# Ordering of the router's logit bank between TensorE and VectorE in the split (early/late) routing phase

A Trainium2 kernel in raw Bass, reviewed for correctness before it was run.

## The reference

~~~python
import jax, jax.numpy as jnp
from jax import lax
import numpy as np
D_MODEL = 1024
BATCH = 1
SEQ = 512
DEPTH = 2
DEC_BATCH = 8
DEC_SEQ = 8
PAST_LEN = 4096
PAGE_SIZE = 128
D_MIX = D_MODEL
LRU_WIDTH = D_MIX // 4
LRU_BLOCKS = 4
LRU_BLOCK_W = LRU_WIDTH // LRU_BLOCKS
LRU_CONV_W = 4
LRU_C = 8.0
SC_WIDTH = D_MIX // 4
SC_CONV_W = 3
MLA_HEADS = 8
QK_NOPE = 64
QK_ROPE = 32
V_HEAD = (D_MIX - LRU_WIDTH - SC_WIDTH) // MLA_HEADS
Q_LORA = 256
KV_LORA = 128
ROPE_THETA = 10000.0
Q_BLOCK = 128
SM_SCALE = (QK_NOPE + QK_ROPE) ** -0.5
N_IN = 2 * LRU_WIDTH + 3 * SC_WIDTH + Q_LORA + KV_LORA + QK_ROPE
N_GROUPS = 4
EXPERTS_PER_GROUP = 4
N_EXPERTS = N_GROUPS * EXPERTS_PER_GROUP
TOP_K = 2
D_FF_EXPERT = D_MODEL // 4
ALPHA = (2 * DEPTH) ** 0.25
BETA = (8 * DEPTH) ** -0.25
LN_EPS = 1e-5
RMS_EPS = 1e-6
kernel_name = "hymba_rglru_sconv_mla_hmoe_step"
def layer_norm(x, g, b):
    xf = x.astype(jnp.float32)
    mu = jnp.mean(xf, axis=-1, keepdims=True)
    var = jnp.mean(jnp.square(xf - mu), axis=-1, keepdims=True)
    return ((xf - mu) * lax.rsqrt(var + LN_EPS) * g + b).astype(x.dtype)
def rms_norm(x, g):
    xf = x.astype(jnp.float32)
    return (xf * lax.rsqrt(jnp.mean(jnp.square(xf), axis=-1, keepdims=True) + RMS_EPS) * g).astype(x.dtype)
def rope(x, pos):
    half = x.shape[-1] // 2
    freqs = ROPE_THETA ** (-jnp.arange(half, dtype=jnp.float32) / half)
    ang = pos.astype(jnp.float32)[:, None] * freqs[None, :]
    cos = jnp.cos(ang)[None, :, None, :]
    sin = jnp.sin(ang)[None, :, None, :]
    x1 = x[..., :half].astype(jnp.float32)
    x2 = x[..., half:].astype(jnp.float32)
    return jnp.concatenate([x1 * cos - x2 * sin, x1 * sin + x2 * cos], axis=-1).astype(x.dtype)
def causal_dwconv(u, prev, w, b):
    width = w.shape[0]
    t = u.shape[1]
    full = jnp.concatenate([prev.astype(u.dtype), u], axis=1)
    out = sum(full[:, k:k + t] * w[k] for k in range(width))
    if b is not None:
        out = out + b
    return out, full[:, t:]
def block_diag(x, w, b):
    bsz, t, _ = x.shape
    xb = x.reshape(bsz, t, LRU_BLOCKS, LRU_BLOCK_W)
    return jnp.einsum('btnc,ncd->btnd', xb, w).reshape(bsz, t, LRU_WIDTH) + b
def _lin_combine(c1, c2):
    a1, b1 = c1
    a2, b2 = c2
    return a1 * a2, a2 * b1 + b2
def rglru(x, h0, gxw, gxb, gaw, gab, lam):
    i_gate = jax.nn.sigmoid(block_diag(x, gxw, gxb).astype(jnp.float32))
    r_gate = jax.nn.sigmoid(block_diag(x, gaw, gab).astype(jnp.float32))
    log_a = -LRU_C * r_gate * jax.nn.softplus(-lam.astype(jnp.float32))
    a = jnp.exp(log_a)
    mult = jnp.sqrt(-jnp.expm1(2.0 * log_a))
    b = mult * i_gate * x.astype(jnp.float32)
    b = jnp.concatenate([b[:, :1] + a[:, :1] * h0.astype(jnp.float32)[:, None, :], b[:, 1:]], axis=1)
    _, h = lax.associative_scan(_lin_combine, (a, b), axis=1)
    return h.astype(x.dtype), h[:, -1].astype(x.dtype)
def mla_attend(q_lat, q_rope, ckv, kr, q_pos, k_pos):
    s = (jnp.einsum('bqhr,bkr->bhqk', q_lat, ckv)
         + jnp.einsum('bqhp,bkp->bhqk', q_rope, kr)).astype(jnp.float32) * SM_SCALE
    s = jnp.where(k_pos[None, None, None, :] <= q_pos[None, None, :, None], s, -jnp.inf)
    p = jax.nn.softmax(s, axis=-1).astype(ckv.dtype)
    return jnp.einsum('bhqk,bkr->bqhr', p, ckv)
def causal_block_attend(q_lat, q_rope, ckv, kr, pos):
    bsz, t, h, r = q_lat.shape
    qb = min(Q_BLOCK, t)
    nb = t // qb
    q_b = q_lat.reshape(bsz, nb, qb, h, r).swapaxes(0, 1)
    r_b = q_rope.reshape(bsz, nb, qb, h, QK_ROPE).swapaxes(0, 1)
    p_b = pos.reshape(nb, qb)
    o = lax.map(lambda a: mla_attend(a[0], a[1], ckv, kr, a[2], pos), (q_b, r_b, p_b))
    return o.swapaxes(0, 1).reshape(bsz, t, h, r)
def hybrid_mixer(x, pos, past_ckv, past_kr, h0, conv_a_prev, conv_b_prev,
                 w_in, lru_conv_w, lru_conv_b, gxw, gxb, gaw, gab, lam, sc_conv_w,
                 q_norm_g, kv_norm_g, w_uq, w_uk, w_uv, w_out):
    bsz, t, _ = x.shape
    proj = jnp.einsum('btd,dn->btn', x, w_in)
    idx = [int(v) for v in np.cumsum([LRU_WIDTH, LRU_WIDTH, SC_WIDTH, SC_WIDTH, SC_WIDTH, Q_LORA, KV_LORA])]
    xa, ga, gb, gc, ub, cq, ckv, kr = jnp.split(proj, idx, axis=-1)
    xa, conv_a_new = causal_dwconv(xa, conv_a_prev, lru_conv_w, lru_conv_b)
    ya, h_last = rglru(xa, h0, gxw, gxb, gaw, gab, lam)
    ya = ya * jax.nn.gelu(ga)
    z = gc * ub
    zc, conv_b_new = causal_dwconv(z, conv_b_prev, sc_conv_w, None)
    yb = gb * zc
    q = jnp.einsum('btq,qn->btn', rms_norm(cq, q_norm_g), w_uq).reshape(bsz, t, MLA_HEADS, QK_NOPE + QK_ROPE)
    q_nope = q[..., :QK_NOPE]
    q_rope = rope(q[..., QK_NOPE:], pos)
    ckv = rms_norm(ckv, kv_norm_g)
    kr = rope(kr[:, :, None, :], pos)[:, :, 0, :]
    q_lat = jnp.einsum('bthn,rhn->bthr', q_nope, w_uk)
    if past_ckv is None:
        o_lat = causal_block_attend(q_lat, q_rope, ckv, kr, pos)
    else:
        keys_ckv = jnp.concatenate([past_ckv, ckv], axis=1)
        keys_kr = jnp.concatenate([past_kr, kr], axis=1)
        k_pos = jnp.arange(keys_ckv.shape[1], dtype=jnp.int32)
        o_lat = mla_attend(q_lat, q_rope, keys_ckv, keys_kr, pos, k_pos)
    yc = jnp.einsum('bthr,rhv->bthv', o_lat, w_uv).reshape(bsz, t, MLA_HEADS * V_HEAD)
    y = jnp.einsum('btm,md->btd', jnp.concatenate([ya, yb, yc], axis=-1), w_out)
    return y, ckv, kr, h_last, conv_a_new, conv_b_new
def hier_moe(x, rg_w, rg_b, re_w, re_b, w_gate, w_up, w_down):
    bsz, t, d = x.shape
    xt = x.reshape(bsz * t, d)
    p_group = jax.nn.softmax((xt @ rg_w + rg_b).astype(jnp.float32), axis=-1)
    g_idx = jnp.argmax(p_group, axis=-1)
    g_prob = jnp.max(p_group, axis=-1)
    logits_e = (xt @ re_w + re_b).astype(jnp.float32).reshape(-1, N_GROUPS, EXPERTS_PER_GROUP)
    logits_in = jnp.take_along_axis(logits_e, g_idx[:, None, None], axis=1)[:, 0]
    p_in = jax.nn.softmax(logits_in, axis=-1)
    top_p, top_i = lax.top_k(p_in, TOP_K)
    weights = top_p / jnp.sum(top_p, axis=-1, keepdims=True) * g_prob[:, None]
    expert_id = g_idx[:, None] * EXPERTS_PER_GROUP + top_i
    combine = jnp.sum(jax.nn.one_hot(expert_id, N_EXPERTS, dtype=jnp.float32) * weights[..., None],
                      axis=1).astype(x.dtype)
    h = jax.nn.silu(jnp.einsum('td,edf->tef', xt, w_gate)) * jnp.einsum('td,edf->tef', xt, w_up)
    y = jnp.einsum('tef,efd->td', h * combine[:, :, None], w_down)
    return y.reshape(bsz, t, d)
def setup_inputs(seed: int = 0) -> dict:
    key = jax.random.key(seed)
    ks = iter(jax.random.split(key, 48))
    def nrm(shape, scale):
        return scale * jax.random.normal(next(ks), shape, jnp.float32)
    n_pages = PAST_LEN // PAGE_SIZE
    n_used = DEC_BATCH * n_pages
    n_pool = n_used + max(1, n_used // 4)
    page_table = jax.random.permutation(next(ks), n_pool)[:n_used].reshape(DEC_BATCH, n_pages).astype(jnp.int32)
    u = jax.random.uniform(next(ks), (DEPTH, LRU_WIDTH), jnp.float32, 0.9, 0.999)
    a0 = u ** (1.0 / LRU_C)
    lru_lambda = jnp.log(a0) - jnp.log1p(-a0)
    return {
        'x_prompt': nrm((BATCH, SEQ, D_MODEL), 1.0),
        'x_sample': nrm((DEC_BATCH, DEC_SEQ, D_MODEL), 1.0),
        'cache_ckv': nrm((DEPTH, n_pool, PAGE_SIZE, KV_LORA), 1.0),
        'cache_krope': nrm((DEPTH, n_pool, PAGE_SIZE, QK_ROPE), 1.0),
        'state_lru_h': nrm((DEPTH, DEC_BATCH, LRU_WIDTH), 0.5),
        'state_lru_conv': nrm((DEPTH, DEC_BATCH, LRU_CONV_W - 1, LRU_WIDTH), 1.0),
        'state_sconv': nrm((DEPTH, DEC_BATCH, SC_CONV_W - 1, SC_WIDTH), 1.0),
        'page_table': page_table,
        'w_in': nrm((DEPTH, D_MODEL, N_IN), D_MODEL ** -0.5),
        'lru_conv_w': nrm((DEPTH, LRU_CONV_W, LRU_WIDTH), LRU_CONV_W ** -0.5),
        'lru_conv_b': nrm((DEPTH, LRU_WIDTH), 0.02),
        'lru_gate_x_w': nrm((DEPTH, LRU_BLOCKS, LRU_BLOCK_W, LRU_BLOCK_W), LRU_BLOCK_W ** -0.5),
        'lru_gate_x_b': nrm((DEPTH, LRU_WIDTH), 0.02),
        'lru_gate_a_w': nrm((DEPTH, LRU_BLOCKS, LRU_BLOCK_W, LRU_BLOCK_W), LRU_BLOCK_W ** -0.5),
        'lru_gate_a_b': nrm((DEPTH, LRU_WIDTH), 0.02),
        'lru_lambda': lru_lambda,
        'sc_conv_w': nrm((DEPTH, SC_CONV_W, SC_WIDTH), SC_CONV_W ** -0.5),
        'q_norm_g': 1.0 + nrm((DEPTH, Q_LORA), 0.02),
        'kv_norm_g': 1.0 + nrm((DEPTH, KV_LORA), 0.02),
        'w_uq': nrm((DEPTH, Q_LORA, MLA_HEADS * (QK_NOPE + QK_ROPE)), Q_LORA ** -0.5),
        'w_uk': nrm((DEPTH, KV_LORA, MLA_HEADS, QK_NOPE), KV_LORA ** -0.5),
        'w_uv': nrm((DEPTH, KV_LORA, MLA_HEADS, V_HEAD), BETA * KV_LORA ** -0.5),
        'w_out': nrm((DEPTH, D_MIX, D_MODEL), BETA * D_MIX ** -0.5),
        'ln_mix_g': 1.0 + nrm((DEPTH, D_MODEL), 0.02),
        'ln_mix_b': nrm((DEPTH, D_MODEL), 0.02),
        'router_group_w': nrm((DEPTH, D_MODEL, N_GROUPS), D_MODEL ** -0.5),
        'router_group_b': nrm((DEPTH, N_GROUPS), 0.01),
        'router_expert_w': nrm((DEPTH, D_MODEL, N_EXPERTS), D_MODEL ** -0.5),
        'router_expert_b': nrm((DEPTH, N_EXPERTS), 0.01),
        'w_gate': nrm((DEPTH, N_EXPERTS, D_MODEL, D_FF_EXPERT), D_MODEL ** -0.5),
        'w_up': nrm((DEPTH, N_EXPERTS, D_MODEL, D_FF_EXPERT), D_MODEL ** -0.5),
        'w_down': nrm((DEPTH, N_EXPERTS, D_FF_EXPERT, D_MODEL), BETA * D_FF_EXPERT ** -0.5),
        'ln_ffn_g': 1.0 + nrm((DEPTH, D_MODEL), 0.02),
        'ln_ffn_b': nrm((DEPTH, D_MODEL), 0.02),
    }
def reference(x_prompt, x_sample, cache_ckv, cache_krope, state_lru_h, state_lru_conv, state_sconv, page_table,
              w_in, lru_conv_w, lru_conv_b, lru_gate_x_w, lru_gate_x_b, lru_gate_a_w, lru_gate_a_b, lru_lambda,
              sc_conv_w, q_norm_g, kv_norm_g, w_uq, w_uk, w_uv, w_out, ln_mix_g, ln_mix_b,
              router_group_w, router_group_b, router_expert_w, router_expert_b, w_gate, w_up, w_down,
              ln_ffn_g, ln_ffn_b):
    b_p, s_p, _ = x_prompt.shape
    b_s, s_s, _ = x_sample.shape
    past_len = page_table.shape[1] * cache_ckv.shape[2]
    pos_p = jnp.arange(s_p, dtype=jnp.int32)
    pos_s = past_len + jnp.arange(s_s, dtype=jnp.int32)
    xp, xs = x_prompt, x_sample
    ckv_p_l, kr_p_l, h_p_l, ca_p_l, cb_p_l = [], [], [], [], []
    ckv_s_l, kr_s_l, h_s_l, ca_s_l, cb_s_l = [], [], [], [], []
    for l in range(DEPTH):
        mix_w = (w_in[l], lru_conv_w[l], lru_conv_b[l], lru_gate_x_w[l], lru_gate_x_b[l],
                 lru_gate_a_w[l], lru_gate_a_b[l], lru_lambda[l], sc_conv_w[l],
                 q_norm_g[l], kv_norm_g[l], w_uq[l], w_uk[l], w_uv[l], w_out[l])
        moe_w = (router_group_w[l], router_group_b[l], router_expert_w[l], router_expert_b[l],
                 w_gate[l], w_up[l], w_down[l])
        h0_p = jnp.zeros((b_p, LRU_WIDTH), xp.dtype)
        ca0_p = jnp.zeros((b_p, LRU_CONV_W - 1, LRU_WIDTH), xp.dtype)
        cb0_p = jnp.zeros((b_p, SC_CONV_W - 1, SC_WIDTH), xp.dtype)
        yp, ckv_p, kr_p, h_p, ca_p, cb_p = hybrid_mixer(xp, pos_p, None, None, h0_p, ca0_p, cb0_p, *mix_w)
        past_ckv = cache_ckv[l][page_table].reshape(b_s, past_len, KV_LORA)
        past_kr = cache_krope[l][page_table].reshape(b_s, past_len, QK_ROPE)
        ys, ckv_s, kr_s, h_s, ca_s, cb_s = hybrid_mixer(xs, pos_s, past_ckv, past_kr, state_lru_h[l],
                                                        state_lru_conv[l], state_sconv[l], *mix_w)
        xp = layer_norm(ALPHA * xp + yp, ln_mix_g[l], ln_mix_b[l])
        xs = layer_norm(ALPHA * xs + ys, ln_mix_g[l], ln_mix_b[l])
        xp = layer_norm(ALPHA * xp + hier_moe(xp, *moe_w), ln_ffn_g[l], ln_ffn_b[l])
        xs = layer_norm(ALPHA * xs + hier_moe(xs, *moe_w), ln_ffn_g[l], ln_ffn_b[l])
        ckv_p_l.append(ckv_p); kr_p_l.append(kr_p); h_p_l.append(h_p); ca_p_l.append(ca_p); cb_p_l.append(cb_p)
        ckv_s_l.append(ckv_s); kr_s_l.append(kr_s); h_s_l.append(h_s); ca_s_l.append(ca_s); cb_s_l.append(cb_s)
    return (xp, xs,
            jnp.stack(ckv_p_l), jnp.stack(kr_p_l), jnp.stack(h_p_l), jnp.stack(ca_p_l), jnp.stack(cb_p_l),
            jnp.stack(ckv_s_l), jnp.stack(kr_s_l), jnp.stack(h_s_l), jnp.stack(ca_s_l), jnp.stack(cb_s_l))
_drawn_inputs = setup_inputs
def setup_inputs(seed=0):
    import zlib
    import numpy as np
    out = dict(_drawn_inputs(seed))
    spreads = {}
    factors = {'cache_ckv': 5.986,
     'cache_krope': 8.0,
     'lru_gate_x_b': 8.0,
     'lru_gate_a_b': 8.0,
     'q_norm_g': 8.0,
     'kv_norm_g': 2.869,
     'router_group_b': 6.62,
     'router_expert_b': 8.0}
    for name, (base, spread) in spreads.items():
        noise = np.random.default_rng([zlib.crc32(name.encode()), seed]).standard_normal(out[name].shape)
        drawn = base * np.exp(spread * noise) if base else spread * noise
        out[name] = __import__('jax').numpy.asarray(drawn.astype(out[name].dtype))
    for name, factor in factors.items():
        out[name] = (out[name] * factor).astype(out[name].dtype)
    return out
~~~

## The kernel before

This version failed with a data race:

~~~text
PsumBankConflict: PSUM bank conflict (core 0): DVE READ(PS) and the earlier PE WRITE(PS) both use PSUM bank 3, partitions 0-31, and nothing orders them: the earlier instruction is PE instruction #1509 and engine DVE is only synchronized with PE instructions through #1486. Two engines may not access one 2048-byte PSUM bank within the same 32-partition quadrant at the same time, reads included and whether or not their bytes overlap (here partitions 0-127 on PE and 0-127 on DVE): the bank is one single-ported RAM per partition and the hardware does not arbitrate. On trn2 the NEFF runs to completion and NRT reports TRAINIUM_NC_ERROR_TYPE_PSUM_COLLISION (NRT_EXEC_COMPLETED_WITH_ERR, code 1004), a colliding read can return corrupted data and a colliding Activation or DVE write is mostly dropped; measured for every pairing of a PE write, an Activation read or write and a DVE read or write in one block, clean across quadrants and across banks. Order the two with a semaphore wait, or put them on different banks. (neuron-cc's scheduler fences such pairs, in a pass concourse does not run; Tile serializes the accesses to each PSUM bank.)
Prior Instruction I-4346 :  PE Matmult out=[dt.float32@PS_set+1600:[[4096, 128], [1, 20]]] in=[dt.float32@wr_set+60:[[160, 128], [1, 20]], dt.float32@xt_mem_set+1984:[[4608, 128], [1, 128]]] start_tensor_calc=False stop_tensor_calc=False tile_size=(128, 128) tile_position=(0, 0) 
[cut]
~~~

Parts that the change does not touch are left out, as marked.

~~~python
from contextlib import ExitStack
import numpy as np
import concourse.bass as bass
from concourse import mybir
F32 = mybir.dt.float32
I32 = mybir.dt.int32
ALU = mybir.AluOpType
ACT = mybir.ActivationFunctionType
AX = mybir.AxisListType.X
P = 128
D = 1024
DEPTH = 2
SEQ = 512
NB = 8
NS = 8
NTOK = SEQ + NB * NS
TILES = 5
HALF = NTOK // 2
KC = D // P
W = 256
NH, NOPE, ROPE, VH = 8, 64, 32, 64
QK = NOPE + ROPE
QL, R = 256, 128
PAST, PAGE = 4096, 128
KEYS_ROW = 8
ROWS_PAGE = PAGE // KEYS_ROW
PAGES_CH = P // ROWS_PAGE
CHUNKS = PAST // PAGE // PAGES_CH
NE, FF = 16, 256
C = 128
SCALE = QK ** -0.5
ALPHA = (2 * DEPTH) ** 0.25
LN_EPS, RMS_EPS = 1e-5, 1e-6
MORE = (NTOK - 1) // C
ORDER = [0, 1, 2, 4, 3]
EARLY = 3
OVER = 2 * NTOK // (C + 1)
SLOTS = (NE + OVER) * C
NEG = -1e30
LA = 3 + SEQ + NB * (3 + NS)
LZ = 2 + SEQ + NB * (2 + NS)
LP = 604
P_CW, P_CB, P_GXB, P_GAB, P_LAM, P_SW, P_QG, P_H0, P_CS, P_SS = 0, 4, 5, 6, 7, 8, 11, 12, 20, 44
NPAR = 60
ST_H, ST_C, ST_S, NST = 0, 9, 36, 54
C_ID, C_TRI, C_ONE, C_MASK, C_NEW, C_CS, C_SEL, C_P16, C_LIM, C_PRI, C_EC, C_GAP, C_IOTA, NCONST = np.cumsum(
    [0, 128, 128, 128, 512, 256, 160, 8, 1, 4, 16, 16, 16, 16]).tolist()
RING = 6
SLAB = KC * W
FIRST_E = 12
LOADS = [10, 9, 9, 9, 10, 10]
PAIRS, HALVES = NB // 2, NB
KROW = KEYS_ROW * (R + ROPE)
KBLK = (R + ROPE) // 32
CK = 2 * KEYS_ROW
KVS, KVS_RING = 13, 9
KV_USES = 4 * HALVES
# ... lines 58 to 79 left out
def build(nc, a, o):
    ctx = ExitStack()
    with ctx:
        def sb(name, shape, dt=F32):
            return ctx.enter_context(nc.sbuf_tensor(name, shape, dt))
        lasting = {}
        for name in ["x_loaded", "table_loaded", "const_loaded", "xs_zeroed", "zero_ready",
                     "dve_start", "layer_end", "layer_go"]:
            lasting[name] = ctx.enter_context(nc.semaphore(name))
# ... lines 89 to 91 left out
        ring_loaded = [ctx.enter_context(nc.semaphore(f"ring_loaded{i}")) for i in range(RING)]
        kv_loaded = [ctx.enter_context(nc.semaphore(f"kv_loaded{i}")) for i in range(KVS)]
        scattered = ctx.enter_context(nc.semaphore("scattered"))
        scattered2 = ctx.enter_context(nc.semaphore("scattered2"))
        g_loaded = [ctx.enter_context(nc.semaphore(f"g_loaded{i}")) for i in range(4)]
        per_layer = []
        def sem(name):
            s = ctx.enter_context(nc.semaphore(name))
# ... lines 100 to 132 left out
        x1_made, x1_taken = sem("x1_made"), sem("x1_taken")
        rt_made, lg_ready, re_ready = sem("rt_made"), sem("lg_ready"), sem("re_ready")
        m_ready, pos_made, early_ready, slots_ready = sem("m_ready"), sem("pos_made"), sem("early_ready"), sem("slots_ready")
        xe_loaded = [sem("xe_loaded0"), sem("xe_loaded1")]
        xet_made, xet_act, xet_dve = sem("xet_made"), sem("xet_act"), sem("xet_dve")
# ... lines 138 to 146 left out
        X = sb("X", [P, TILES, D])
# ... lines 148 to 150 left out
        CKV = sb("CKV", [P, TILES, R])
        KR = sb("KR", [P, TILES, ROPE])
        CKT = sb("CKT", [P, NTOK])
        KRT = sb("KRT", [ROPE, NTOK])
# ... lines 155 to 169 left out
        PN = sb("PN", [P, PAIRS * 64])
# ... lines 171 to 176 left out
        PS = ctx.enter_context(nc.psum_tensor("PS", [P, 8, 512], F32))
# ... lines 178 to 180 left out
        PD = xt_mem[:, 0:2048]
        PTD = xt_mem[:, 2048:4096].rearrange("p (m n) -> p m n", m=4)
        OL = xt_mem[:, NH * SEQ:KC * NTOK]
# ... lines 184 to 187 left out
        PTN = gatew[:, :, :, :].rearrange("p a b c -> p (a b c)")[0:64, :]
# ... lines 189 to 209 left out
        PT = v3(take(TILES * 416), TILES)
        cqT = v3(take(2 * NTOK), 2)
        Q = v3(take(2 * 768), 2)
        at[0] = 0
        KT = v3(take(NH * SEQ)[0:QK, :], NH)
        V = v3(take(4 * NH * VH), 4)
        lru_at = at[0]
        xa_pad, z_pad, XC, SI, SR, A, U = (v3(take(2 * LP), 2) for _ in range(7))
        ZC = U
        rope_tmp = v3(take(4 * 640), 4)
        junk = take(QL)
        ST = v3(take(2 * NST), 2)
# ... lines 222 to 229 left out
        KTD = take(2 * 2 * CK * (R + ROPE)).rearrange("p (h c n) -> p h c n", h=2, c=2)
# ... lines 231 to 234 left out
        OLT = arena[:, 4096:4608].rearrange("p (h t) -> p h t", h=NH)
# ... lines 236 to 240 left out
        VV = v3(take(2 * D), 2)
        xe_at = at[0]
        XE = v3(take(2 * D), 2)
        XET = take(2 * D).rearrange("p (b k n) -> p b k n", b=2, k=KC)
        SG = v3(take(2 * 2 * C), 2)
        HT = take(2 * 2 * C).rearrange("p (b k n) -> p b k n", b=2, k=2)
        YE = v3(take(2 * D), 2)
        g_at = at[0]
        take(4 * D)
        G = [v3(arena[:, at_:at_ + 2 * D], 2) for at_ in (g_at, g_at + 2 * D, xe_at, xe_at + 2 * D)]
# ... lines 251 to 257 left out
        GE, EL, EQ, POSF, DG = r5(4), r5(NE), r5(NE), r5(NE), r5(5)
        MM = r_take(3 * TILES * NE).rearrange("p (k t e) -> p k t e", k=3, t=TILES)
        GEA = v3(r_take(EARLY * NE), EARLY)
        PICK = r_take(2 * TILES * NE)
        SC = v3(r_take(8 * TILES), 8)
        SL = v3(r_take(2 * TILES), 2)
        OTC = v3(r_take(NE * MORE), NE)
        OT, INC, OB, CUM = r_take(NE + 1), r_take(NE + 1), r_take(NE), r_take(NE)
        OVF = r_take(1 + OVER)[0:1, :]
        OVT = PICK[0:1, 0:OVER * NE].rearrange("p (i e) -> p i e", i=OVER)
        SSQ, RST = small[:, 0:10], small[:, 10:20]
        sp8, lam_t = small[:, 20:22], small[:, 22:26]
        MX, NM = small[:, 26:29], small[:, 29:32]
        MC, RS = small[0:64, 32:33], small[0:64, 33:34]
        BN = sb("BN", [P, 2, 16])
        LSUM = sb("LSUM", [P, 4, NH])
        RL = sb("RL", [P, 4, NH])
        eps = sb("eps", [P, 3])
        HS = sb("HS", [P, 2, NB])
        xs = nc.dram_tensor("xs", (SLOTS, D), F32, kind="Internal").ap()
        ys = nc.dram_tensor("ys", (SLOTS, D), F32, kind="Internal").ap()
# ... lines 279 to 451 left out
        def _(pool):
            pool.memset(zero[:, :], 0.0).then_inc(zero_ready, 1)
            with pool.Fori(0, DEPTH) as l:
# ... lines 455 to 472 left out
                def scatter(idx, p, k, signal, **limit):
                    t = ORDER[p]
                    pool.indirect_dma_start(out=xs, out_offset=bass.IndirectOffsetOnAxis(ap=idx[0:rows(t), k, p:p + 1], axis=0),
                                            in_=X[0:rows(t), t, :], in_offset=None, **limit).then_inc(signal, 16)
                pool.wait_ge(early_ready, 1)
                pool.wait_ge(xs_zeroed, 32)
                pool.wait_ge(x_ready, EARLY)
# ... lines 480 to 723 left out
        def _(dve):
# ... lines 725 to 733 left out
            with dve.Fori(0, DEPTH) as l:
# ... lines 735 to 953 left out
                                             op0=ALU.mult, op1=ALU.add).then_inc(o1_taken, 1)
                dve.wait_ge(pv_made, 4 * NH)
                dve.wait_ge(ot_made, 4)
                for u in range(6):
                    turn_k(u)
                for n in range(HALVES):
                    max_d(n)
                    if n == 0:
                        max_new()
                    if n % 2 == 1:
                        smallest(n // 2)
                    for u in range(4 * n + 6, min(4 * n + 8, KV_USES)):
                        turn_k(u)
                    if n % 2 == 0 and n >= 2:
                        combine(n // 2 - 1)
                    for u in range(4 * n + 8, min(4 * n + 10, KV_USES)):
                        turn_k(u)
                combine(PAIRS - 1)
                dve.wait_ge(olt_made, 1)
                for q in range(2):
                    dve.tensor_copy(OLT.rearrange("p h (j q s) -> p j q h s", j=NB // 2, q=2)[:, :, q],
                                    PS[:, 4, :].rearrange("p (j q h s) -> p j q h s", j=NB // 2, q=2, h=NH)[:, :, q]
                                    ).then_inc(olt_taken, 1)
                def stats(p):
                    r = rows(ORDER[p])
                    v, bn = VV[0:r, p % 2, :], BN[0:r, p % 2, :]
                    own(dve.bn_stats(bn[:, 0:6], v[:, 0:512]))
                    own.link(dve.bn_stats(bn[:, 6:12], v[:, 512:1024]))
                    dve.bn_aggr(bn[:, 12:14], bn[:, 0:12]).then_inc(var_ready, 1)
                def inverse(n, p):
                    bn = BN[0:rows(ORDER[p]), p % 2, :]
                    dve.wait_ge(std_ready, n * TILES + p + 1)
                    own(dve.reciprocal(bn[:, 15:16], bn[:, 14:15]))
                def gain(p):
                    t = ORDER[p]
                    r = rows(t)
                    v, bn = VV[0:r, p % 2, :], BN[0:r, p % 2, :]
                    own.link(dve.scalar_tensor_tensor(out=v, in0=v, scalar=bn[:, 12:13], in1=ln_rows[0:r, 0, :], op0=ALU.subtract, op1=ALU.mult))
                    dve.scalar_tensor_tensor(out=X[0:r, t, :], in0=v, scalar=bn[:, 15:16], in1=ln_rows[0:r, 1, :], op0=ALU.mult, op1=ALU.add
                                             ).then_inc(x_ready, 1)
                def residual(p):
                    t = ORDER[p]
                    r = rows(t)
                    dve.wait_ge(y_made, p + 1)
                    if p >= 2:
                        dve.wait_ge(x_ready, p - 1)
                    if t == 4:
                        for q in range(2):
                            ins = dve.scalar_tensor_tensor(out=VV[0:64, p % 2, 512 * q:512 * q + 512], in0=X[0:64, 4, 512 * q:512 * q + 512], scalar=ALPHA,
                                                           in1=PS[64 * q:64 * q + 64, 2, :], op0=ALU.mult, op1=ALU.add)
                        ins.then_inc(y_taken, 1)
                    else:
                        b = 2 * (t % 2) if p < EARLY else 0
                        dve.scalar_tensor_tensor(out=VV[0:r, p % 2, :], in0=X[0:r, t, :], scalar=ALPHA,
                                                 in1=PS[0:r, b:b + 2, :].rearrange("p a b -> p (a b)"),
                                                 op0=ALU.mult, op1=ALU.add).then_inc(y_taken, 1)
                    dve.wait_ge(y_taken, p + 1)
                    stats(p)
                dve.wait_ge(ln_loaded, 16)
                own(dve.memset(OT[:, 0:1], 0.0))
                def norm_mix(p):
                    residual(p)
                    inverse(0, p)
                    gain(p)
                norm_mix(0)
                norm_mix(1)
                dve.wait_ge(yc_made, 1)
                dve.tensor_copy(catT[64:P, 4:8, SEQ:NTOK], v3(PS[0:64, 6, 0:256], 4)).then_inc(yc_dve, 1)
                norm_mix(2)
                norm_mix(3)
                def over16(ap, n):
                    return ap.unsqueeze(2).to_broadcast([P, n, NE])
                def each(ap, n):
                    return ap.unsqueeze(1).to_broadcast([P, n, ap.shape[1]])
                def route(p0, p1):
                    n = p1 - p0
                    lg = v3(PS[:, 3, 32 * p0:32 * p1], n)
                    lg_g, lg_e = lg[:, :, 0:4], lg[:, :, 4:20].rearrange("p t (g e) -> p t g e", g=4)
                    ge, el, eq = GE[:, p0:p1, :], EL[:, p0:p1, :], EQ[:, p0:p1, :]
                    g_max, g_top, m1, t1, m2, t2 = (SC[:, k, p0:p1] for k in range(6))
                    own.link(dve.tensor_reduce(g_max, lg_g, AX, ALU.max))
                    own.link(dve.tensor_tensor(ge, lg_g, g_max.unsqueeze(2).to_broadcast([P, n, 4]), ALU.is_equal))
                    own.link(dve.tensor_tensor(ge, ge, each(pri[:, 0:4], n), ALU.mult))
                    own.link(dve.tensor_reduce(g_top, ge, AX, ALU.max))
                    own.link(dve.tensor_tensor(ge, ge, g_top.unsqueeze(2).to_broadcast([P, n, 4]), ALU.subtract))
                    own.link(dve.scalar_tensor_tensor(out=el.rearrange("p t (g e) -> p t g e", g=4), in0=ge.unsqueeze(3).to_broadcast([P, n, 4, 4]),
                                                      scalar=-NEG, in1=lg_e, op0=ALU.mult, op1=ALU.add))
                    for k, (m, top) in enumerate([(m1, t1), (m2, t2)]):
                        mm = MM[:, k, p0:p1, :]
                        own.link(dve.tensor_reduce(m, el, AX, ALU.max))
                        own.link(dve.tensor_tensor(eq, el, over16(m, n), ALU.is_equal))
                        own.link(dve.tensor_tensor(eq, eq, each(pri, n), ALU.mult))
                        own.link(dve.tensor_reduce(top, eq, AX, ALU.max))
                        own.link(dve.tensor_tensor(mm, eq, over16(top, n), ALU.is_equal))
                        if k == 0:
                            own.link(dve.scalar_tensor_tensor(out=el, in0=mm, scalar=NEG, in1=el, op0=ALU.mult, op1=ALU.add))
                    dve.tensor_tensor(MM[:, 2, p0:p1, :], MM[:, 0, p0:p1, :], MM[:, 1, p0:p1, :], ALU.add).then_inc(m_ready, 1)
                    own(dve.tensor_tensor(DG[:, p0:p1, 0:4], lg_g, g_max.unsqueeze(2).to_broadcast([P, n, 4]), ALU.subtract))
                    own(dve.tensor_tensor(DG[:, p0:p1, 4], m2, m1, ALU.subtract))
                def pick(dst, places, p0, p1):
                    n = p1 - p0
                    both = PICK[:, 0:2 * n * NE].rearrange("p (k t e) -> p k t e", k=2, t=n)
                    own.link(dve.tensor_tensor(both, MM[:, 0:2, p0:p1, :], places.unsqueeze(1).to_broadcast([P, 2, n, NE]), ALU.mult))
                    own.link(dve.tensor_reduce(SL[:, :, p0:p1], both, AX, ALU.add))
                    return dve.tensor_copy(dst, SL[:, :, p0:p1])
                route(0, EARLY)
                dve.wait_ge(m_ready, 1)
                own.link(dve.tensor_tensor(CUM, MM[:, 2, 0, :], MM[:, 2, 1, :], ALU.add))
                own(dve.tensor_tensor(CUM, CUM, MM[:, 2, 2, :], ALU.add))
                posf, eq = POSF[:, 0:EARLY, :], EQ[:, 0:EARLY, :]
                pos = v3(PS[:, 2, 0:EARLY * NE], EARLY)
                dve.wait_ge(pos_made, 1)
                own(dve.tensor_tensor(posf, pos, each(first_slot, EARLY), ALU.add))
                own.link(dve.tensor_scalar(GEA, pos, float(C), None, ALU.is_ge))
                own.link(dve.scalar_tensor_tensor(out=eq, in0=GEA, scalar=1e6, in1=posf, op0=ALU.mult, op1=ALU.add))
                pick(slot_a[:, :, :], eq, 0, EARLY).then_inc(early_ready, 1)
                norm_mix(4)
                dve.wait_ge(rt_made, 2)
                route(EARLY, TILES)
                dve.sem_inc(lg_ready, 1)
                own.settle()
                n = TILES - EARLY
                posf, eq = POSF[:, EARLY:TILES, :], EQ[:, EARLY:TILES, :]
                pos = v3(PS[:, 2, 64:64 + n * NE], n)
                dve.wait_ge(pos_made, 2)
                own(dve.tensor_tensor(posf, pos, each(first_slot, n), ALU.add))
                own.link(dve.tensor_tensor(OTC, PS[:, 2, 128:128 + NE].unsqueeze(2).to_broadcast([P, NE, MORE]), each(limits, NE), ALU.is_gt))
                own.link(dve.tensor_reduce(OT[:, 1:NE + 1], OTC, AX, ALU.add))
                own.link(dve.tensor_tensor_scan(INC, ones[:, 0:NE + 1], OT, 0.0, ALU.mult, ALU.add))
                own.link(dve.scalar_tensor_tensor(out=OB, in0=INC[:, 0:NE], scalar=float(C), in1=gap, op0=ALU.mult, op1=ALU.add))
                own.link(dve.scalar_tensor_tensor(out=eq, in0=pos, scalar=float(C), in1=each(OB, n), op0=ALU.is_ge, op1=ALU.mult))
                own.link(dve.tensor_tensor(posf, posf, eq, ALU.add))
                pick(slot_i[:, :, EARLY:TILES], posf, EARLY, TILES).then_inc(slots_ready, 1)
                posf, eq = POSF[:, 0:EARLY, :], EQ[:, 0:EARLY, :]
                own.link(dve.tensor_tensor(eq, GEA, each(OB, EARLY), ALU.mult))
                own.link(dve.tensor_tensor(posf, posf, eq, ALU.add))
                own(pick(slot_i[:, :, 0:EARLY], posf, 0, EARLY))
                own.link(dve.tensor_scalar(GEA, GEA, -1e6, 1e6, ALU.mult, ALU.add))
                own.link(dve.tensor_tensor(posf, posf, GEA, ALU.add))
                own(pick(slot_b[:, :, :], posf, 0, EARLY))
                own.settle()
                own.link(dve.tensor_tensor(OVT, INC[0:1, 1:NE + 1].unsqueeze(1).to_broadcast([1, OVER, NE]),
                                           iota.unsqueeze(2).to_broadcast([1, OVER, NE]), ALU.is_le))
                own.link(dve.tensor_reduce(OVF[:, 1:1 + OVER], OVT, AX, ALU.add))
                own.link(dve.tensor_scalar(OVF[:, 1:1 + OVER], OVF[:, 1:1 + OVER], float(NE - 1), None, ALU.min))
                own.link(dve.tensor_copy(OVF[:, 0:1], INC[0:1, NE:NE + 1]))
                dve.tensor_copy(over_i[:, :], OVF).then_inc(slots_ready, 1)
                dve.wait_ge(re_ready, 1)
                g_sum, w_all = SC[:, 6, :], SC[:, 7, :]
                own.link(dve.tensor_reduce(g_sum, DG[:, :, 0:4], AX, ALU.add))
                own.link(dve.scalar_tensor_tensor(out=w_all, in0=DG[:, :, 4], scalar=1.0, in1=g_sum, op0=ALU.add, op1=ALU.mult))
                own.link(dve.tensor_scalar(w_all, w_all, ALPHA, None, ALU.mult))
                own.link(dve.reciprocal(w12[:, 0, :], w_all))
                own.link(dve.tensor_tensor(w12[:, 1, :], w12[:, 0, :], DG[:, :, 4], ALU.mult))
                def xet_copy(e, q):
                    dve.wait_ge(xet_made, 2 * e + 2)
                    dve.tensor_copy(XET[:, q, 4:8, :], v3(PS[:, 1, :], 4)).then_inc(xet_dve, 1)
                def h_mul(e, q):
                    dve.wait_ge(silu_ready, e + 1)
                    dve.tensor_tensor(HT[:, q, :, :], v3(SG[:, q, :], 2), v3(PS[:, 2 + q, 2 * C:4 * C], 2), ALU.mult).then_inc(h_ready, 1)
                def ye_copy(e, q, wait_store):
                    dve.wait_ge(dn_made, 2 * e + 2)
                    if wait_store is not None:
                        dve.wait_ge(ye_stored[q], wait_store)
                    dve.tensor_copy(YE[:, q, 512:1024], PS[:, 5 + 2 * q, :]).then_inc(ye_dve, 1)
                xet_copy(0, 0)
                h_mul(0, 0)
                xet_copy(1, 1)
                h_mul(1, 1)
                xet_copy(2, 0)
                ye_copy(0, 0, None)
                h_mul(2, 0)
                xet_copy(3, 1)
                ye_copy(1, 1, None)
                with dve.Fori(0, 6) as i:
                    for q in range(2):
                        h_mul(2 * i + 3 + q, 1 - q)
                        xet_copy(2 * i + 4 + q, q)
                        ye_copy(2 * i + 2 + q, q, i * 16 + 16)
                h_mul(15, 1)
                ye_copy(14, 0, 16 * 7)
                ye_copy(15, 1, 16 * 7)
                n_over = dve.value_load(over_i[0:1, 0:1], min_val=0, max_val=OVER)
                with dve.If(n_over > 0):
                    with dve.Fori(0, n_over) as i:
                        dve.wait_ge(ov_pe, 3 * i + 1)
                        dve.tensor_copy(XET[:, 0, 4:8, :], v3(PS[:, 1, :], 4)).then_inc(ov_dve, 1)
                        dve.wait_ge(ov_act, 3 * i + 2)
                        dve.tensor_tensor(HT[:, 0, :, :], v3(SG[:, 0, :], 2), v3(PS[:, 2, 2 * C:4 * C], 2), ALU.mult).then_inc(ov_dve, 1)
                        dve.wait_ge(ov_pe, 3 * i + 3)
                        dve.wait_ge(ye_stored[0], 16 * NE // 2)
                        dve.tensor_copy(YE[:, 0, 512:1024], PS[:, 5, :]).then_inc(ov_dve, 1)
                dve.wait_ge(ln_loaded, 32)
                for p, t in enumerate(ORDER):
                    r, q = rows(t), p % 2
                    if p >= 2:
                        dve.wait_ge(x_ready, TILES + p - 1)
                    dve.wait_ge(g_loaded[p % 4], l * (64 if p % 4 == 0 else 32) + (64 if p == 4 else 32))
                    own.link(dve.scalar_tensor_tensor(out=VV[0:r, q, :], in0=G[p % 4][0:r, 0, :], scalar=w12[0:r, 0, p:p + 1],
                                                      in1=X[0:r, t, :], op0=ALU.mult, op1=ALU.add))
                    dve.scalar_tensor_tensor(out=VV[0:r, q, :], in0=G[p % 4][0:r, 1, :], scalar=w12[0:r, 1, p:p + 1],
                                             in1=VV[0:r, q, :], op0=ALU.mult, op1=ALU.add).then_inc(v_used, 1)
                    dve.wait_ge(v_used, p + 1)
                    stats(p)
                    if p >= 1:
                        gain(p - 1)
                    inverse(1, p)
                gain(TILES - 1)
                dve.drain()
                dve.sem_inc(layer_end, 1)
                dve.wait_ge(layer_go, l + 1)
        @block.tensor
        def _(pe):
            pe.wait_ge(const_loaded, 16)
            pe.wait_ge(x_loaded, 32)
            with pe.Fori(0, DEPTH) as l:
# ... lines 1170 to 1392 left out
                    for j in range(PAIRS):
                        ins = pe.transpose(PS[0:64, 7, P * j:P * j + P], PN[:, 64 * j:64 * j + 64], ident)
                    ins.then_inc(ptn_made, 1)
                def weigh_new():
                    pe.wait_ge(ptn_taken, 1)
                    for j in range(PAIRS):
                        for c in range(2):
                            ins = pe.matmul(PS[64 * c:64 * c + 64, 7, R * j:R * j + R], PTN[:, P * j + 64 * c:P * j + 64 * c + 64], CKV[0:64, 4, :],
                                            start=True, stop=True)
                    ins.then_inc(on_made, 1)
                pe.wait_ge(qr_ready, 1)
                pe.wait_ge(ql_taken, 1)
                pe.wait_ge(q4_loaded, 16 * 19)
                score_d(0)
                score_new()
                for n in range(1, HALVES):
                    turn_pd(4 * n - 4)
                    score_d(n)
                    if n == 2:
                        weigh_new()
                    for g in range(1, 4):
                        turn_pd(4 * n - 4 + g)
                    for g in range(4):
                        weigh_d(4 * n - 4 + g)
                    if n == 1:
                        turn_pn()
                last = 4 * (HALVES - 1)
                turn_pd(last)
                turn_pd(last + 1)
                weigh_d(last)
                turn_pd(last + 2)
                weigh_d(last + 1)
                turn_pd(last + 3)
                weigh_d(last + 2)
                weigh_d(last + 3)
                def turn_ol():
                    pe.wait_ge(o1_taken, PAIRS)
                    for j in range(NB // 2):
                        ins = pe.transpose(PS[:, 4, P * j:P * j + P], OL[:, R * j:R * j + R], ident)
                    ins.then_inc(olt_made, 1)
                def values():
                    pe.wait_ge(olt_taken, 2)
                    for h in range(NH):
                        ins = pe.matmul(PS[0:VH, 5 + h % 2, 64 * (h // 2):64 * (h // 2) + 64], w_uv[:, VH * h:VH * h + VH], OLT[:, h, :], start=True, stop=True)
                    ins.then_inc(yc_made, 1)
                for s in range(4, 6):
                    pe.wait_ge(ring_loaded[s], loaded(l, s, 1))
                pe.wait_ge(wo_loaded, 32)
                def mix_out(p, quarters=range(4)):
                    t = ORDER[p]
                    if p >= 2:
                        pe.wait_ge(y_taken, p - 1)
                    if t == 4:
                        for n in range(2):
                            for c in range(KC):
                                for q in range(2):
                                    ins = pe.matmul(PS[64 * q:64 * q + 64, 2, 256 * n:256 * n + 256], catT[:, c, cols(t)],
                                                    v3(w_outs[2 * q + n], KC)[:, c, :], start=(c == 0), stop=(c == KC - 1))
                        ins.then_inc(y_made, 1)
                        return
                    b = 2 * (t % 2) if p < EARLY else 0
                    for n in quarters:
                        for c in range(KC):
                            ins = pe.matmul(PS[0:rows(t), b + n // 2, 256 * (n % 2):256 * (n % 2) + 256], catT[:, c, cols(t)],
                                            v3(w_outs[n], KC)[:, c, :], start=(c == 0), stop=(c == KC - 1))
                    if n == 3:
                        ins.then_inc(y_made, 1)
                def logits(p):
                    t = ORDER[p]
                    pe.wait_ge(x1_taken, 2 * p + 2)
                    lg = PS[:, 3, 32 * p:32 * p + 20]
                    pe.matmul(lg[0:rows(t), :], ones[0:1, 0:rows(t)], rbias[0:1, :], start=True, stop=False)
                    for c in range(KC):
                        ins = pe.matmul(lg[0:rows(t), :], xT[:, c, cols(t)], wr[:, c, :], start=False, stop=(c == KC - 1))
                    return ins
                def places(p0, p1, at_):
                    n = p1 - p0
                    out = PS[:, 2, at_:at_ + n * NE]
                    pe.matmul(out, tri, MM[:, 2, p0:p1, :], start=True, stop=True, skip_group_check=True)
                    for p in range(p0, p1 - 1):
                        r, m = rows(ORDER[p]), p1 - 1 - p
                        ins = pe.matmul(v3(out[:, (p + 1 - p0) * NE:], m), ones[0:r, :], MM[0:r, 2, p, :].unsqueeze(1).to_broadcast([r, m, NE]),
                                        start=False, stop=True, skip_group_check=True)
                    return ins
                mix_out(0)
                turn_ol()
                mix_out(1)
                values()
                mix_out(2)
                pe.wait_ge(yc_act, 1)
                pe.wait_ge(yc_dve, 1)
                turn_x1(0)
                turn_x1(1)
                mix_out(3)
                turn_x1(2)
                pe.wait_ge(rout_loaded, 32)
                for p in range(EARLY):
                    ins = logits(p)
                ins.then_inc(rt_made, 1)
                mix_out(4, [0, 1])
                pe.wait_ge(m_ready, 1)
                pe.wait_ge(y_taken, 4)
                places(0, EARLY, 0).then_inc(pos_made, 1)
                mix_out(4, [2, 3])
                turn_x1(3)
                logits(3)
                turn_x1(4)
                logits(4).then_inc(rt_made, 1)
                pe.wait_ge(m_ready, 2)
                places(EARLY, TILES, 64)
                pe.matmul(PS[:, 2, 64:64 + 2 * NE].rearrange("p (t e) -> p t e", t=2), ones, CUM.unsqueeze(1).to_broadcast([P, 2, NE]),
                          start=False, stop=True, skip_group_check=True)
                count = PS[:, 2, 128:128 + NE]
                pe.matmul(count, ones, CUM, start=True, stop=False)
                pe.matmul(count, ones[0:64, :], MM[0:64, 2, 3, :], start=False, stop=False)
                pe.matmul(count, ones, MM[:, 2, 4, :], start=False, stop=True).then_inc(pos_made, 1)
                pe.wait_ge(slots_ready, 2)
                def turn_e(src, ins_sem):
                    for half in range(2):
                        for i in range(4):
                            ins = pe.transpose(PS[:, half, P * i:P * i + C], src[:, 4 * half + i::KC], ident)
                        if ins_sem is xet_made or half == 1:
                            ins.then_inc(ins_sem, 1)
                def gate_up(q, slots, ins_sem):
                    for n in range(4):
                        w = v3(slab(slots[n // 2]), KC)
                        for c in range(KC):
                            ins = pe.matmul(PS[:, 2 + q, C * n:C * n + C], w[:, c, P * (n % 2):P * (n % 2) + P], XET[:, q, c, :],
                                            start=(c == 0), stop=(c == KC - 1))
                    ins.then_inc(ins_sem, 1)
                def down(q, slot, ins_sem):
                    for n in range(2):
                        for k in range(2):
                            ins = pe.matmul(PS[:, 4 + 2 * q + n, :], HT[:, q, k, :], v3(slab(slot), 2)[:, k, 512 * n:512 * n + 512],
                                            start=(k == 0), stop=(k == 1))
                        if ins_sem is dn_made or n == 1:
                            ins.then_inc(ins_sem, 1)
                def t_step(e, q, i):
                    pe.wait_ge(xe_loaded[q], i * 16 + 16)
                    if not isinstance(e, int) or e > 0:
                        pe.wait_ge(xet_act, e)
                        pe.wait_ge(xet_dve, e)
                    turn_e(XE[:, q, :], xet_made)
                def g_step(e, q, i):
                    for k in range(2):
                        pe.wait_ge(ring_loaded[3 * q + k], loaded(l, 3 * q + k, eload(3 * q + k, i)))
                    pe.wait_ge(xet_act, e + 1)
                    pe.wait_ge(xet_dve, e + 1)
                    if not isinstance(e, int) or e >= 2:
                        pe.wait_ge(h_ready, e - 1)
                    gate_up(q, [3 * q, 3 * q + 1], gu_made)
                def d_step(e, q, i):
                    pe.wait_ge(ring_loaded[3 * q + 2], loaded(l, 3 * q + 2, eload(3 * q + 2, i)))
                    pe.wait_ge(h_ready, e + 1)
                    if not isinstance(e, int) or e >= 2:
                        pe.wait_ge(ye_act, e - 1)
                        pe.wait_ge(ye_dve, e - 1)
                    down(q, 3 * q + 2, dn_made)
                t_step(0, 0, 0)
                g_step(0, 0, 0)
                t_step(1, 1, 0)
                g_step(1, 1, 0)
                t_step(2, 0, 1)
                d_step(0, 0, 0)
                g_step(2, 0, 1)
                t_step(3, 1, 1)
                d_step(1, 1, 0)
                with pe.Fori(0, 6) as i:
                    g_step(2 * i + 3, 1, i + 1)
                    t_step(2 * i + 4, 0, i + 2)
                    d_step(2 * i + 2, 0, i + 1)
                    g_step(2 * i + 4, 0, i + 2)
                    t_step(2 * i + 5, 1, i + 2)
                    d_step(2 * i + 3, 1, i + 1)
                g_step(15, 1, 7)
                d_step(14, 0, 7)
                d_step(15, 1, 7)
                n_over = pe.value_load(over_i[0:1, 0:1], min_val=0, max_val=OVER)
                with pe.If(n_over > 0):
                    pe.wait_ge(ye_act, NE)
                    pe.wait_ge(ye_dve, NE)
                    with pe.Fori(0, n_over) as i:
                        pe.wait_ge(ov_loaded, i * 64 + 64)
                        turn_e(XE[:, 0, :], ov_pe)
                        pe.wait_ge(ov_act, 3 * i + 1)
                        pe.wait_ge(ov_dve, 3 * i + 1)
                        gate_up(0, [0, 1], ov_pe)
                        pe.wait_ge(ov_dve, 3 * i + 2)
                        down(0, 2, ov_pe)
                        pe.wait_ge(ov_act, 3 * i + 3)
                        pe.wait_ge(ov_dve, 3 * i + 3)
                pe.drain()
                pe.sem_inc(layer_end, 1)
                pe.wait_ge(layer_go, l + 1)
_OUTS = [("y_p", (1, 512, 1024)), ("y_s", (8, 8, 1024)), ("ckv_p", (2, 1, 512, 128)), ("kr_p", (2, 1, 512, 32)),
         ("h_p", (2, 1, 256)), ("ca_p", (2, 1, 3, 256)), ("cb_p", (2, 1, 2, 256)), ("ckv_s", (2, 8, 8, 128)),
         ("kr_s", (2, 8, 8, 32)), ("h_s", (2, 8, 256)), ("ca_s", (2, 8, 3, 256)), ("cb_s", (2, 8, 2, 256))]
def _constants():
    c = np.zeros((P, NCONST), np.float32)
    p = np.arange(P)
    c[:, C_ID:C_ID + P] = np.eye(P)
    c[:, C_TRI:C_TRI + P] = p[:, None] < p[None, :]
    c[:, C_ONE:C_ONE + P] = 1
    c[:, C_MASK:C_MASK + SEQ] = np.where(np.arange(SEQ)[None] - (SEQ - P) <= p[:, None], 0, NEG)
    pair, key = np.arange(PAIRS * 64)[None] // 64, np.arange(PAIRS * 64)[None] % 64
    seen = (key // NS == 2 * pair + p[:, None] // 64) & (key % NS <= p[:, None] % NS)
    c[:, C_NEW:C_NEW + PAIRS * 64] = np.where(seen, 0, NEG)
    pos = np.concatenate([np.arange(SEQ), PAST + np.arange(NB * NS) % NS, np.zeros(64)]).astype(np.float32)
    freqs = np.float32(10000.0) ** (-np.arange(16, dtype=np.float32) / np.float32(16))
    ang = pos[:, None] * freqs[None, :]
    both = np.concatenate([np.cos(ang), np.sin(ang)], 1).reshape(TILES, P, 32)
# ... lines 1604 to 1613 left out
def kernel(**inputs):
# ... lines 1615 to 1617 left out
    L = DEPTH
# ... lines 1619 to 1653 left out
    for k, v in arr.items():
        v = np.ascontiguousarray(v)
        arrays[f"in_{k}"] = v
        a[k] = nc.dram_tensor(f"in_{k}", v.shape, mybir.dt.from_np(v.dtype), kind="ExternalInput").ap()
    for k, shape in _OUTS:
        o[k] = nc.dram_tensor(f"out_{k}", shape, F32, kind="ExternalOutput").ap()
# ... lines 1660 to 1663 left out
~~~

## The change

The router runs in two parts, tiles 0 to 2 early and the last two tiles late, so that scattering to the experts can start while the remaining mixer output is still being normalised. Both parts keep their logits in PSUM bank 3. The change makes VectorE wait for the first three tiles' logits before it routes them, and makes TensorE wait until the early routing has finished before it writes the next tile's logits into that bank.

~~~diff
--- before.py
+++ after.py
@@ -1055,8 +1055,9 @@
                     both = PICK[:, 0:2 * n * NE].rearrange("p (k t e) -> p k t e", k=2, t=n)
                     own.link(dve.tensor_tensor(both, MM[:, 0:2, p0:p1, :], places.unsqueeze(1).to_broadcast([P, 2, n, NE]), ALU.mult))
                     own.link(dve.tensor_reduce(SL[:, :, p0:p1], both, AX, ALU.add))
                     return dve.tensor_copy(dst, SL[:, :, p0:p1])
+                dve.wait_ge(rt_made, 1)
                 route(0, EARLY)
                 dve.wait_ge(m_ready, 1)
                 own.link(dve.tensor_tensor(CUM, MM[:, 2, 0, :], MM[:, 2, 1, :], ALU.add))
                 own(dve.tensor_tensor(CUM, CUM, MM[:, 2, 2, :], ALU.add))
@@ -1494,8 +1495,9 @@
                 pe.wait_ge(y_taken, 4)
                 places(0, EARLY, 0).then_inc(pos_made, 1)
                 mix_out(4, [2, 3])
                 turn_x1(3)
+                pe.wait_ge(early_ready, 1)
                 logits(3)
                 turn_x1(4)
                 logits(4).then_inc(rt_made, 1)
                 pe.wait_ge(m_ready, 2)
~~~

## The check

The check is the build for the chip, then a run in the instruction-level simulator with its race detector on. The run must end, and the outputs must be finite and agree with the reference within bounds. The ways it can end:

A. it passes
B. a data race: two accesses to the same memory (SBUF, PSUM or DRAM) that nothing orders, a PSUM bank conflict among them
C. a semaphore race: a wait that different increments can meet, or an increment or clear that is not ordered with a wait and can change what the wait sees
D. deadlock or hang: instructions wait on each other for ever, whether the build finds the cycle, the simulator stops, or the run times out
E. NaN or inf turns up in an output or on the way
F. wrong values: finite, but they differ from the reference by more than the check allows
G. a read of memory that was never written or still holds another tile's data, or an access out of bounds
H. the build refuses the kernel: no space, an operand or instruction that the hardware rules do not allow, or a check of the builder such as low-precision accumulation
I. the chip stops the program with an error

## The review, before the run

**Bank 3, first direction (PE writes, DVE reads).** The reported write is at element 1600 of `PS`. That is 3·512 + 64, the third tile's slice, written inside `logits(2)`. The reader is `route(0, EARLY)`, which takes `PS[:, 3, 0:96]`. PE increments `rt_made` on the last matmul of the `for p in range(EARLY)` loop. `dve.wait_ge(rt_made, 1)` therefore covers all 27 matmuls. The later `dve.wait_ge(rt_made, 2)` still matches `logits(4).then_inc(rt_made, 1)`.

**Bank 3, second direction (DVE reads, PE overwrites).** `route` signals `m_ready` before its last read of the bank, the `DG[:, p0:p1, 0:4]` subtraction that takes `lg_g`. PE's `m_ready` wait thus does not protect that read. `x_ready` at 4 does not either, because `norm_mix(3)` now precedes `route(0, EARLY)`.

The Trainium skill, page "PSUM — Partial Sum Buffer", says that conflicts go by bank and quadrant, so the disjoint columns 96..115 would not help. `pe.wait_ge(early_ready, 1)` stands before `logits(3)`. `early_ready` is incremented by the `slot_a` copy, which comes after the `DG` reads and after several linked waits. This direction is closed.

**Bank 3 afterwards.** The second `route` reads columns 96..159 after `rt_made` reaches 2. PE next writes the bank in `gate_up(1, ...)`, behind `pe.wait_ge(slots_ready, 2)`. That signal comes after every logit read.

**Deadlock.**
- DVE waiting for `rt_made` 1 needs `turn_x1(0..2)`, `mix_out(3)` and the evacuations counted by `x1_taken`. None of these needs DVE work beyond `norm_mix(3)`. The failing run had already reached `logits(2)` with DVE in `route`, so this prefix runs.
- PE waiting for `early_ready` needs DVE to pass `pos_made` 1. PE signals that earlier, at `places(0, EARLY, 0)`.
- `norm_mix(4)` needs `y_made` 5. `mix_out(4, [2, 3])` supplies it before the new PE wait.
- `turn_x1(3)` is also issued before that wait, so its evacuation on ScalarE is not held back. No cycle appears.

**Semaphore counts.** Per layer, `early_ready` gets one increment in the shown code and `rt_made` gets two, all from one engine each. Waiting does not consume a count, so Pool's `early_ready` wait is unaffected. Both are created by `sem(...)`, and the new waits precede each engine's `layer_end`. The second layer sees the same counts.

**Bank 2.** `residual(3)` reads it, and `pe.wait_ge(y_taken, 4)` precedes `places(0, EARLY, 0)`. DVE reads `pos` after `pos_made` 1. PE's next write there follows `m_ready` 2, later in DVE order than those reads.

**Banks 0 and 1.** `mix_out(4)` waits for `y_taken` 3. `turn_e` comes after `turn_x1(4)`, which needs the fifth tile normalised.

**Uninitialised rows.** `logits(3)` writes 64 rows, but `route` reads 128. Rows 64..127 of columns 96..115 hold finite data from `mix_out(1)`, which filled banks 2 and 3. The resulting 0/1 masks in `MM` touch only unused output rows: `tri` is strictly triangular, and the count matmul uses `MM[0:64, 2, 3, :]`.

**Slot arithmetic.** `CUM` sums three full tiles and feeds the second `places` group without clearing it. The `count` group starts only after that group has finished. The early/late slot split with 1e6 as the out-of-range marker is exact in fp32. Neither line of the change alters values.

**Least trusted place.** `dve.sem_inc(lg_ready, 1)` comes before `own.settle()`. If `own` only increments and the waiter reads `DG`, the signal could run ahead of the `DG` writes. The layer end uses `dve.drain()` before `sem_inc`, which makes the contrast visible. The waiter and the helper are not shown and the lines are unchanged. The two-tile structure around them looks settled, so this stays a residual risk. The ScalarE code and the banks of `turn_x1` are also hidden; the `yc_act` and `yc_dve` waits before it suggest banks 4 to 7.

Chances: A 79%, B 8%, C 1%, D 4%, E 1%, F 4%, G 1%, H 1%, I 1%.

Forecast: A.

## The result

The version failed with a data race.

~~~text
RaceCondition: Single-core race (core 0)
READ(arena) without proper synchronization with prior op WRITE(arena) which is DVE instruction #472, but this READ is only synchronized with DVE instructions through #470.
Prior Instruction I-2211 : DVE TensorTensor out=[dt.float32@arena_set+9491:[[17800, 128], [5, 2], [1, 4]]] in=[dt.float32@PS_set+1632:[[4096, 128], [32, 2], [1, 4]], dt.float32@arena_set+9952:[[17800, 128], [1, 2], [0, 4]]] op=AluOpType.subtract  update:S[dve_own]++1
Current Instruction I-1166 : ACT Activation wait:S[lg_ready]>=1 out=[dt.float32@arena_set+9476:[[17800, 128], [1, 25]]] in=[dt.float32@arena_set+9476:[[17800, 128], [1, 25]], 0, 1, 0] func=ActivationFunctionType.Exp  update:S[re_ready]++1
~~~

## The repair

A later version passed the same check. Against the failing version:

~~~diff
--- before.py
+++ after.py
@@ -1065,20 +1065,20 @@
                 pos = v3(PS[:, 2, 0:EARLY * NE], EARLY)
                 dve.wait_ge(pos_made, 1)
                 own(dve.tensor_tensor(posf, pos, each(first_slot, EARLY), ALU.add))
                 own.link(dve.tensor_scalar(GEA, pos, float(C), None, ALU.is_ge))
                 own.link(dve.scalar_tensor_tensor(out=eq, in0=GEA, scalar=1e6, in1=posf, op0=ALU.mult, op1=ALU.add))
                 pick(slot_a[:, :, :], eq, 0, EARLY).then_inc(early_ready, 1)
                 norm_mix(4)
                 dve.wait_ge(rt_made, 2)
                 route(EARLY, TILES)
+                own.settle()
                 dve.sem_inc(lg_ready, 1)
-                own.settle()
                 n = TILES - EARLY
                 posf, eq = POSF[:, EARLY:TILES, :], EQ[:, EARLY:TILES, :]
                 pos = v3(PS[:, 2, 64:64 + n * NE], n)
                 dve.wait_ge(pos_made, 2)
                 own(dve.tensor_tensor(posf, pos, each(first_slot, n), ALU.add))
                 own.link(dve.tensor_tensor(OTC, PS[:, 2, 128:128 + NE].unsqueeze(2).to_broadcast([P, NE, MORE]), each(limits, NE), ALU.is_gt))
                 own.link(dve.tensor_reduce(OT[:, 1:NE + 1], OTC, AX, ALU.add))
                 own.link(dve.tensor_tensor_scan(INC, ones[:, 0:NE + 1], OT, 0.0, ALU.mult, ALU.add))
                 own.link(dve.scalar_tensor_tensor(out=OB, in0=INC[:, 0:NE], scalar=float(C), in1=gap, op0=ALU.mult, op1=ALU.add))
~~~

## Why

The fault is the pair of lines after the second routing call:

`dve.sem_inc(lg_ready, 1)`
`own.settle()`

`lg_ready` tells ScalarE that the logit differences in `DG` are ready. The signal is sent before VectorE has waited for the instructions that write them.

The addresses in the message identify the writer. Its input starts at `PS_set+1632`, which is 3·512 + 96. That is bank 3, column 32·3, the start of `lg` in `route(EARLY, TILES)`. Its output pattern `[5, 2], [1, 4]` at `arena_set+9491` covers two tiles of four columns, with a row of five. ScalarE's Exp covers 25 elements from 9476, which is all of `DG`: five tiles of five columns. 9491 − 9476 is 15, so the writer starts at tile position 3. The writer is therefore this line:

`own(dve.tensor_tensor(DG[:, p0:p1, 0:4], lg_g, ..., ALU.subtract))`

The order of events on VectorE is as follows.

1. `route` issues its linked chain, ending with the `is_equal` into `mm`.
2. It issues the add into `MM[:, 2, p0:p1, :]`, which raises `m_ready`.
3. It issues the two `DG` subtractions. Each is wrapped in plain `own(...)`; the message shows the first raising `dve_own` by one.
4. `dve.sem_inc(lg_ready, 1)` comes next, with no wait on `dve_own` after step 3.
5. `own.settle()` follows, too late for anyone who has already seen `lg_ready`.

By this order, if the subtraction is #472, the `MM` add is #471 and the last `is_equal` is #470. That matches "only synchronized with DVE instructions through #470": the last completion VectorE itself waited for was the end of the linked chain. The body of `own` is not printed, so the mapping of #470 and #471 is an inference from the code order.

The waiter is the ScalarE Exp, `wait:S[lg_ready]>=1`, which rewrites `DG` in place and raises `re_ready`. It is ordered after the semaphore increment, and the increment is not ordered after the `DG` write. The second subtraction, into `DG[:, p0:p1, 4]`, stands in the same position. The detector stopped at the first pair.

The first routing call's `DG` columns are not the problem. Many linked waits on the same engine follow them before `lg_ready` is raised.

The change under review neither caused nor touched this. The two lines stood in the earlier version, which stopped at the bank 3 conflict between `logits(2)` and the first `route`. In the same layer the second `route` comes later on VectorE, so that run ended before it judged this signal there. The bank 3 conflict is not what this run reports.

The whole repair is the move of `own.settle()` above `dve.sem_inc(lg_ready, 1)`. Judging by the passing run, VectorE then waits for its outstanding `dve_own` increments, both `DG` writes among them, before it signals. The later slot arithmetic still comes after the settle, so nothing loses its ordering.

This is a cure: the signal now follows the data. Since nothing else differs, the passing run also shows that the two waits added on `rt_made` and `early_ready` neither hang nor leave another reported race. It does not show whether each of them is necessary on its own.

The evidence does not settle what values the Exp would have read.

## On a chip

It could do harm: the Trainium skill, page "PSUM — Partial Sum Buffer", says that a semaphore operation run by the sequencer waits only for earlier instructions to be dispatched, so the increment can fire while they are still in flight. ScalarE could then take the exponential of old `DG` contents, or have its result overwritten by the late subtraction, and the expert weights of the last two tiles would be wrong with no error. How often the timing would allow it is not shown; the subtractions are very small.

## The review in hindsight

The review named the very line. Under "Least trusted place" it wrote "If `own` only increments and the waiter reads `DG`, the signal could run ahead of the `DG` writes", which is the fault. It then let it go with "The two-tile structure around them looks settled, so this stays a residual risk", gave B 8% and forecast A.

That step assumed that unchanged lines had been proven. The previous run stopped in the first `route`, and this signal comes after the second.

The waiter and the helper were left out, but both conditions could be inferred from printed code. VectorE waits for `re_ready` and then sums `DG[:, :, 0:4]` as the softmax denominator. Nothing on VectorE had exponentiated those differences, so another engine had to do so between `lg_ready` and `re_ready`, and it had to read `DG`.

For the helper, dependent steps use `own.link`, and the two `DG` writes use plain `own`. An `own.settle()` directly after the signal is best explained by writes still outstanding at that point.

The checks of bank 3, the deadlock order and the semaphore counts fit the later passing run.

## What to carry to other kernels

When a signal is sent by a separate semaphore instruction and not attached to the producing instruction, look for a completion wait or a drain on that engine between the last write and the signal. A wait placed just after the signal orders what the sender does later, and does not protect an engine that acts on that signal. When a fix removes the first reported race, give unchanged signals later on the same path the same scrutiny, because the earlier run may have ended before it reached them.
